# A change to a kernel

A Trainium2 kernel in raw Bass. Each change is traced through the code before it is run; then its result is given, and at the end why.

## The inputs

From the reference program:

~~~python
D_MODEL = 1024
BATCH = 1
SEQ = 2048
DEPTH = 1
EPS = 1e-6
HEAD_DIM = 64
GLA_HEADS = 4
GLA_DK = 48
GLA_DV = 96
GLA_WIDTH = GLA_HEADS * GLA_DV
GLA_GATE_RANK = 16
GLA_GATE_TEMP = 16.0
GLA_CHUNK = 64
LRU_WIDTH = 256
LRU_BLOCKS = 8
LRU_BLOCK = LRU_WIDTH // LRU_BLOCKS
LRU_C = 8.0
LRU_CONV = 4
SWA_HEADS = 6
SWA_WIDTH = SWA_HEADS * HEAD_DIM
DILATED_PATTERNS = ((128, 1), (512, 4), (2048, 16))
SWA_BLOCK = 128
ROPE_THETA = 500000.0
ROPE_DIM = HEAD_DIM // 4
MIX_WIDTH = GLA_WIDTH + LRU_WIDTH + SWA_WIDTH
FFN_DIM = 2816
FFN_CONV = 3
IN_SPLITS = (GLA_HEADS * GLA_DK, GLA_HEADS * GLA_DK, GLA_WIDTH, GLA_WIDTH, GLA_GATE_RANK,
             LRU_WIDTH, LRU_WIDTH, SWA_WIDTH, SWA_WIDTH, SWA_WIDTH)
IN_COLS = sum(IN_SPLITS)
kernel_name = 'hymba_style_gla_rglru_dilated_swa_trunk'
_drawn_inputs = setup_inputs
def setup_inputs(seed: int = 0) -> dict:
    key = jax.random.key(seed)
    ks = jax.random.split(key, 22)
    a0 = jax.random.uniform(ks[12], (DEPTH, LRU_WIDTH), jnp.float32, minval=0.9, maxval=0.999)
    a_base = a0 ** (1.0 / LRU_C)
    lru_lambda = jnp.log(a_base) - jnp.log1p(-a_base)
    return {
        'x': jax.random.normal(ks[0], (BATCH, SEQ, D_MODEL), jnp.float32),
        'norm_mix': _gain(ks[1], (DEPTH, D_MODEL)),
        'w_in': _normal(ks[2], (DEPTH, D_MODEL, IN_COLS), D_MODEL ** -0.5),
        'gla_w_gate': _normal(ks[3], (DEPTH, GLA_GATE_RANK, GLA_HEADS * GLA_DK), GLA_GATE_RANK ** -0.5),
        'gla_b_gate': _normal(ks[4], (DEPTH, GLA_HEADS * GLA_DK), 0.1),
        'gla_norm': _gain(ks[5], (DEPTH, GLA_DV)),
        'lru_conv_w': _normal(ks[6], (DEPTH, LRU_CONV, LRU_WIDTH), LRU_CONV ** -0.5),
        'lru_conv_b': _normal(ks[7], (DEPTH, LRU_WIDTH), 0.02),
        'lru_w_a': _normal(ks[8], (DEPTH, LRU_BLOCKS, LRU_BLOCK, LRU_BLOCK), LRU_BLOCK ** -0.5),
        'lru_b_a': _normal(ks[9], (DEPTH, LRU_WIDTH), 0.1),
        'lru_w_x': _normal(ks[10], (DEPTH, LRU_BLOCKS, LRU_BLOCK, LRU_BLOCK), LRU_BLOCK ** -0.5),
        'lru_b_x': _normal(ks[11], (DEPTH, LRU_WIDTH), 0.1),
        'lru_lambda': lru_lambda,
        'lru_norm': _gain(ks[13], (DEPTH, LRU_WIDTH)),
        'swa_norm': _gain(ks[14], (DEPTH, SWA_WIDTH)),
        'w_out': _normal(ks[15], (DEPTH, MIX_WIDTH, D_MODEL), MIX_WIDTH ** -0.5),
        'norm_ffn': _gain(ks[16], (DEPTH, D_MODEL)),
        'ffn_w_up': _normal(ks[17], (DEPTH, D_MODEL, 2 * FFN_DIM), D_MODEL ** -0.5),
        'ffn_conv_w': _normal(ks[18], (DEPTH, FFN_CONV, 2 * FFN_DIM), FFN_CONV ** -0.5),
        'ffn_conv_b': _normal(ks[19], (DEPTH, 2 * FFN_DIM), 0.02),
        'ffn_w_down': _normal(ks[20], (DEPTH, FFN_DIM, D_MODEL), FFN_DIM ** -0.5),
        'norm_final': _gain(ks[21], (D_MODEL,)),
    }
def setup_inputs(seed=0):
    import zlib
    import numpy as np
    out = dict(_drawn_inputs(seed))
    spreads = {}
    factors = {'gla_b_gate': 4.209, 'lru_b_a': 5.98, 'lru_b_x': 4.622, 'ffn_conv_b': 4.633}
    for name, (base, spread) in spreads.items():
        noise = np.random.default_rng([zlib.crc32(name.encode()), seed]).standard_normal(out[name].shape)
        drawn = base * np.exp(spread * noise) if base else spread * noise
        out[name] = __import__('jax').numpy.asarray(drawn.astype(out[name].dtype))
    for name, factor in factors.items():
        out[name] = (out[name] * factor).astype(out[name].dtype)
    return out
~~~

## The kernel

This version passes the check below. Parts that the changes do not touch are left out, as marked.

~~~python
from contextlib import ExitStack
import numpy as np
import concourse.bass as bass
from concourse import mybir
F32 = mybir.dt.float32
F32R = mybir.dt.float32r
BF16 = mybir.dt.bfloat16
ALU = mybir.AluOpType
ACT = mybir.ActivationFunctionType
AX = mybir.AxisListType
P = 128
D = 1024
KT = D // P
S = 2048
# ... lines 15 to 32 left out
def input_projection(nc, x_t, norm_gain, w_tiles, proj_t):
    with ExitStack() as ctx:
# ... lines 35 to 49 left out
        staged = sb("staged", [P, 2, NB])
# ... lines 51 to 93 left out
        def _(sp):
# ... lines 95 to 109 left out
            def store_first(n):
                sp.wait_ge(bank_free, 8 + n + 1)
                sp.dma_start(proj_t[n % 2][:, blk(n // 2)], staged[:, n % 2, :]).then_inc(stored[n % 2], 16)
            def store_tile(t):
                for b in range(BLOCKS):
                    sp.wait_ge(bank_free, BLOCKS * t + (8 + b + 1))
                    sp.dma_start(proj_t[t][:, blk(b)], staged[:, b % 2, :]).then_inc(stored[b % 2], 16)
# ... lines 117 to 194 left out
        def _(dve):
# ... lines 196 to 211 left out
            def drain(n, bank, b, use):
                dve.wait_ge(product_done, n + 1)
                dve.wait_ge(stored[bank % 2], 16 * (use + 1))
                dve.tensor_tensor(staged[:, bank % 2, :], banks[bank][:, :], rstd[:, blk(b)], ALU.mult).then_inc(bank_free, 1)
# ... lines 216 to 297 left out
def dilated_attention(nc, proj_t, rope, rotate, masks, ident, ident_bf, head_scales, o_scratch):
    with ExitStack() as ctx:
# ... lines 300 to 334 left out
        staged = sem("staged")
# ... lines 336 to 371 left out
        def _(pool):
# ... lines 373 to 383 left out
            for j, (pat, r, b) in enumerate(blocks):
# ... lines 385 to 389 left out
                if pat < 2:
                    prev = first - dil * SPAN if b else first
                    pool.tensor_copy(k_s[:, j % 2, :, 0:SPAN], tokens(1, prev, dil)).then_inc(staged, 1)
                    pool.tensor_copy(k_s[:, j % 2, :, SPAN:2 * SPAN], tokens(1, first, dil)).then_inc(staged, 1)
                else:
                    pool.tensor_copy(k_s[:, j % 2, :, 0:SPAN], tokens(1, first, dil)).then_inc(staged, 1)
                pool.tensor_copy(v_s[:, j % 2, :, :], tokens(2, first, dil)).then_inc(staged, 1)
        def staged_after(j, wide):
            return 3 * j + 3 if wide else 2 * j + (2 + PAIRED)
# ... lines 399 to 436 left out
                    stage_queries(j + 2)
            turned_odd(PAIRED + SINGLE - 1, 1, False, False)
        @block.vector
        def _(dve):
            dve.sem_inc(roped, 2)
            dve.sem_inc(times_sin, 2)
            for slot in range(2):
                dve.memset(v_tok[:, slot, :, :], 1.0).then_inc(v_ready, 1)
            with dve.Fori(0, BLOCKS) as i:
                for m in range(2 * GROUPS):
                    n = 2 * GROUPS * i + m
                    at = bass.ds(i * NB, NB)
                    dve.wait_ge(rotated, n + 1)
                    dve.wait_ge(roped, n + 1)
                    dve.tensor_tensor(rope_s[:, m % 2, :], s_bank[m % 2][:, :], cos_sin[:, 1, at], ALU.mult).then_inc(times_sin, 1)
                    dve.wait_ge(times_sin, n + 3)
                    dve.wait_ge(times_cos, n + 1)
                    dve.tensor_tensor(qkv[:, m // GROUPS, m % GROUPS, at], rope_c[:, m % 2, :], rope_s[:, m % 2, :],
                                      ALU.add).then_inc(roped, 1)
            def maxima(j, slot, wide, g, fresh):
                width = (2 if wide else 1) * SPAN
                dve.wait_ge(scores_ready, GROUPS * j + (g + 1))
                dve.tensor_reduce(o_sb[:, slot, NEG + 2 * g:NEG + 2 * g + 2],
                                  s_bank[g][:, 0:2 * width].rearrange("p (h k) -> p h k", h=2), AX.X, ALU.max,
                                  negate=True).then_inc(max_ready, 1)
            def turned_even(j, slot, wide, g, fresh):
                n = (4 if wide else 2) * SPAN
                dve.wait_ge(pt_done, GROUPS * j + (g + 1))
                if not fresh:
                    dve.wait_ge(o_done, j)
                dve.tensor_copy(probs_t[:, g, 0:n], t_bank[(slot + g) % 2][:, 0:n]).then_inc(pt_even, 1)
            def take_sums(j, slot):
                dve.wait_ge(o_done, j + 1)
                dve.tensor_copy(o_sb[:, slot, 0:NEG], o_bank[slot][:, 0:NEG]).then_inc(o_ready, 1)
            def take_v(j, slot):
                dve.wait_ge(vt_done, j + 1)
                dve.tensor_copy(v_tok[:, slot, :, 0:HD], v_bank[:, 0:HEADS * HD].rearrange("p (h d) -> p h d", h=HEADS)
                                ).then_inc(v_ready, 1)
            def start(j, slot, wide, fresh, uses):
                for g in range(GROUPS):
                    if g == 0 and uses:
                        dve.wait_ge(stored[slot], uses)
                    maxima(j, slot, wide, g, True)
                take_v(j, slot)
            def body(j, slot, wide, uses, last_fresh=False):
                if uses is not None:
                    dve.wait_ge(stored[slot], uses)
                maxima(j, slot, wide, 0, True)
                turned_even(j - 1, 1 - slot, wide, 0, last_fresh)
                maxima(j, slot, wide, 1, True)
                maxima(j, slot, wide, 2, True)
                turned_even(j - 1, 1 - slot, wide, 2, last_fresh)
                take_sums(j - 1, 1 - slot)
                take_v(j, slot)
            def finish(j, slot, wide):
                turned_even(j, slot, wide, 0, False)
                turned_even(j, slot, wide, 2, False)
                take_sums(j, slot)
            dve.wait_ge(v_ready, 2)
            start(0, 0, True, True, None)
            body(1, 1, True, None, True)
            with dve.Fori(0, PAIRED // 2 - 1) as i:
                body(2 * i + 2, 0, True, 16 * (i + 1))
                body(2 * i + 3, 1, True, 16 * (i + 1))
            finish(PAIRED - 1, 1, True)
            start(PAIRED, 0, False, False, 16 * (PAIRED // 2))
            body(PAIRED + 1, 1, False, 16 * (PAIRED // 2))
            with dve.Fori(0, SINGLE // 2 - 1) as i:
                body(2 * i + (PAIRED + 2), 0, False, 16 * (i + (PAIRED // 2 + 1)))
                body(2 * i + (PAIRED + 3), 1, False, 16 * (i + (PAIRED // 2 + 1)))
            finish(PAIRED + SINGLE - 1, 1, False)
        @block.tensor
        def _(pe):
            pe.wait_ge(consts_in, 16 * 6)
            pe.wait_ge(q_in, 16)
            pe.wait_ge(k_in, 16)
            with pe.Fori(0, BLOCKS) as i:
                for m in range(2 * GROUPS):
                    pe.wait_ge(times_sin, 2 * GROUPS * i + (m + 1))
                    pe.matmul(s_bank[m % 2][:, :], rot_w[:, :], qkv[:, m // GROUPS, m % GROUPS, bass.ds(i * NB, NB)],
# ... lines 517 to 523 stand in the diff
                ins.then_inc(vt_done, 1)
# ... lines 525 to 530 stand in the diff
                if wide:
                    at = mask[:, bass.ds(j, 1), :] if not isinstance(j, int) else mask[:, j:j + 1, :]
                else:
                    at = mask[:, 1:2, SPAN:2 * SPAN]
                for hh in range(2):
                    pe.matmul(s_bank[g][:, hh * width:(hh + 1) * width], idb[:, :], at.rearrange("p o k -> p (o k)"),
                              start=(hh == 0), stop=False, skip_group_check=True)
                for hh in range(2):
                    ins = pe.matmul(s_bank[g][:, hh * width:(hh + 1) * width], q_s[:, slot, g, hh, :],
                                    k_s[:, slot, g, 0:width], start=False, stop=(hh == 1), skip_group_check=True)
                ins.then_inc(scores_ready, 1)
            def turn_probs(j, slot, wide, g, fresh):
                pe.wait_ge(probs_ready, GROUPS * j + (g + 1))
                if g == 2:
                    pe.wait_ge(pt_even, 2 * j + 1)
                elif not fresh:
                    pe.wait_ge(pt_odd, j) if g == 0 else pe.wait_ge(pt_even, 2 * j)
                for c in range(4 if wide else 2):
                    ins = pe.transpose(t_bank[(slot + g) % 2][:, c * SPAN:(c + 1) * SPAN],
                                       probs[:, g, c * SPAN:(c + 1) * SPAN], idf[:, :])
                ins.then_inc(pt_done, 1)
            def sums(j, slot, wide, g):
                if g == 1:
                    pe.wait_ge(pt_odd, j + 1)
                else:
                    pe.wait_ge(pt_even, 2 * j + (1 if g == 0 else 2))
                if g == 0:
                    pe.wait_ge(v_ready, j + 3)
                for hh in range(2):
                    h = 2 * g + hh
                    out = o_bank[slot][:, h * OW:(h + 1) * OW]
                    if wide:
                        pe.matmul(out, probs_t[:, g, 2 * hh * SPAN:(2 * hh + 1) * SPAN], v_tok[:, 1 - slot, h, :], start=True, stop=False)
                        ins = pe.matmul(out, probs_t[:, g, (2 * hh + 1) * SPAN:(2 * hh + 2) * SPAN], v_tok[:, slot, h, :], start=False, stop=True)
                    else:
                        ins = pe.matmul(out, probs_t[:, g, hh * SPAN:(hh + 1) * SPAN], v_tok[:, slot, h, :], start=True, stop=True)
# ... lines 567 to 578 stand in the diff
                for g in range(GROUPS):
                    scores(j, slot, wide, g, fresh)
            def finish(j, slot, wide):
                for g in range(GROUPS):
                    turn_probs(j, slot, wide, g, False)
                    if g:
                        sums(j, slot, wide, g - 1)
                sums(j, slot, wide, GROUPS - 1)
            start(0, 0, True, True)
            body(1, 1, True, True)
            with pe.Fori(0, PAIRED // 2 - 1) as i:
                body(2 * i + 2, 0, True)
                body(2 * i + 3, 1, True)
            finish(PAIRED - 1, 1, True)
            start(PAIRED, 0, False, False)
            body(PAIRED + 1, 1, False)
            with pe.Fori(0, SINGLE // 2 - 1) as i:
                body(2 * i + (PAIRED + 2), 0, False)
                body(2 * i + (PAIRED + 3), 1, False)
            finish(PAIRED + SINGLE - 1, 1, False)
GH = 4
DK = 48
DV = 96
GP = GH // 2
CH = 128
CHUNKS = NB // CH
RANK = 16
TEMP = 16.0
LIMIT = 80.0 * TEMP
AW = GH * DV
def gated_linear_attention(nc, proj_t, gate_w, gate_b, chunk_starts, causal, ident, norm_gain, mix_t):
    with ExitStack() as ctx:
        used = []
        ctx.callback(free_semaphores, nc, used)
        def sb(name, shape, dt=F32):
            return ctx.enter_context(nc.sbuf_tensor("gl_" + name, shape, dt))
        def sem(name):
            used.append(nc.alloc_semaphore("gl_" + name))
            return used[-1]
        q_in = sb("q_in", [P, 2, GP, NB])
        k_in = sb("k_in", [P, 2, GP, NB])
        v_in = sb("v_in", [P, 2, 3, NB])
        low_rank = sb("low_rank", [RANK, 2, NB])
        w_gate = sb("w_gate", [RANK, GP, P])
        b_gate = sb("b_gate", [P, GP])
        starts = sb("starts", [P, NB])
        keep = sb("keep", [P, 2, CH], mybir.dt.uint32)
        idf = sb("idf", [P, P])
        gain = sb("gain", [P, 3])
        eps = sb("eps", [P, 1])
        z = sb("z", [P, GP, NB])
        z_abs = sb("z_abs", [P, GP, NB])
        log_g = sb("log_g", [P, GP, NB])
        cum = sb("cum", [P, GP, NB])
        to_mid = sb("to_mid", [P, GP, NB])
        to_end = sb("to_end", [P, GP, NB])
        to_border = sb("to_border", [P, GP, NB])
        e_mid = sb("e_mid", [P, GP, NB])
        e_mid_inv = sb("e_mid_inv", [P, GP, NB])
        e_cum = sb("e_cum", [P, GP, NB])
        q_mid = sb("q_mid", [P, GP, NB])
        k_mid = sb("k_mid", [P, GP, NB])
        q_start = sb("q_start", [P, GP, NB])
        k_end = sb("k_end", [P, GP, NB])
        qk_border = sb("qk_border", [P, GP, NB])
        v_tok = sb("v_tok", [P, 2, AW])
        k_tok = sb("k_tok", [P, 2, GP, P])
        scores = sb("scores", [P, 2, GH, CH])
        state = sb("state", [P, 2, GP, DV])
        o_all = sb("o_all", [P, S // CH, AW])
        square = sb("square", [P, AW * 4])
        ss = sb("ss", [P, S // CH * GH])
        rstd = sb("rstd", [P, S // CH * GH])
        o_n = sb("o_n", [P, CHUNKS, AW])
        gate_r = sb("gate_r", [P, 3, S])
        def bank(name):
            return ctx.enter_context(nc.psum_tensor("gl_bank_" + name, [P, NB], F32))
        z_bank, v_bank, k_bank, st_bank = bank("z"), bank("v"), bank("k"), bank("st")
        s_bank = [bank(f"s{i}") for i in range(2)]
        o_bank = [bank(f"o{i}") for i in range(2)]
        consts_in = sem("consts_in")
        zeroed = sem("zeroed")
        loaded = [sem(f"loaded{i}") for i in range(2)]
        r_loaded = sem("r_loaded")
        z_ready = sem("z_ready")
# ... lines 664 to 1923 left out
~~~

## The check

Each version is built for the chip and then run in the instruction-level simulator with its race detector on. The run must end, and the outputs must be finite and agree with the reference within bounds. A version can fail by a data race, a semaphore race, a deadlock, NaN or inf, wrong values, a read of memory that it has not written, or a refusal by the build. The simulator fills memory that was never written with NaN and refuses most reads of bytes that still belong to an earlier tile. The race detector takes semaphore waits and drains, with what follows from them, as order. Queue order serves between TensorE's matmuls and transposes, except in the row-tile case below; on another engine it does not order a compute instruction's write after an earlier compute instruction's read, whatever the distance. It also counts as data races, when nothing orders them, two engines on one PSUM bank and 32-partition quadrant, reads included; two matmuls from different row tiles of one tiling mode into one bank and quadrant; and two Pool instructions in which different Q7 cores both read or both write the same 16 partitions, the cores being counted from each operand's start partition. A wait on an engine's compute instruction covers its earlier compute instructions. Most reads of SBUF or PSUM bytes last written under another tensor's name are refused, padding included.

## Change 1, to the kernel above

~~~diff
--- before.py
+++ after.py
@@ -517,7 +517,6 @@
                               start=True, stop=True).then_inc(rotated, 1)
             pe.wait_ge(times_sin, 2 + 2 * GROUPS * BLOCKS)
             def turn_v(j, slot, wide):
-                pe.wait_ge(staged, staged_after(j, wide))
                 pe.wait_ge(v_ready, j + 2)
                 for g in range(GROUPS):
                     ins = pe.transpose(v_bank[:, g * SPAN:(g + 1) * SPAN], v_s[:, slot, g, :], idf[:, :])
@@ -525,6 +524,7 @@
             def scores(j, slot, wide, g, fresh):
                 width = (2 if wide else 1) * SPAN
                 if g == 0:
+                    pe.wait_ge(staged, staged_after(j, wide))
                     pe.wait_ge(q_staged, 2 * j + 2)
                 if not fresh:
                     pe.wait_ge(probs_ready, GROUPS * j + (g - 2))
@@ -567,12 +567,12 @@
                 if g == GROUPS - 1:
                     ins.then_inc(o_done, 1)
             def body(j, slot, wide, last_fresh=False):
-                turn_v(j, slot, wide)
                 for g in range(GROUPS):
                     scores(j, slot, wide, g, False)
                     turn_probs(j - 1, 1 - slot, wide, g, last_fresh)
                     if g:
                         sums(j - 1, 1 - slot, wide, g - 1)
+                turn_v(j, slot, wide)
                 sums(j - 1, 1 - slot, wide, GROUPS - 1)
             def start(j, slot, wide, fresh):
                 turn_v(j, slot, wide)
~~~

### Trace

1. The diff, hunk by hunk.
 - Hunk 1 deletes `pe.wait_ge(staged, staged_after(j, wide))` from `turn_v`. It touches semaphore `staged` and the reads of `v_s[:, slot, g, :]`.
 - Hunk 2 adds the same wait to `scores`, under `if g == 0:`, before the `q_staged` wait.
 - Hunk 3 moves `turn_v(j, slot, wide)` in PE's `body` from the front to after the group loop, before the last `sums`. It touches `v_bank`, `vt_done` and `v_ready`. `start` appears as context and still begins with `turn_v`.

2. Count of `staged`. With `pat < 2`, Pool increments after two `k_s` copies and one `v_s` copy, so block j ends at 3j+3 and `staged_after(0, True)` is 3. The `v_s` copy is the last of the three. For single blocks it is 2j+2+PAIRED, which fits 3·PAIRED + 2·(j−PAIRED) + 2. The moved wait has the right value for both `k_s` and `v_s`.

3. Does `body` still order its `turn_v` behind the `v_s` copy? For j=1, slot 1: `scores(1, 1, True, 0, False)` waits for `staged` 6, and `turn_v` is later on the same PE stream. For j=2 the value is 9. A middle trip, j=10, waits for 33 before its transposes. The read after Pool's write is therefore ordered in `body`, closed by the new line in `scores`.

4. Can the later `turn_v` deadlock against DVE? At j=1, PE's `turn_v` needs `v_ready` 3: two from the memsets and one from `take_v(0, 0)` in DVE's `start`. PE then runs `sums(0, 0, True, 2)`, which posts `o_done`. DVE's `body(1, ...)` takes `take_sums(0, 0)` on `o_done` 1, then `take_v(1, 1)` on `vt_done` 2. PE issues both producers without waiting for those two DVE instructions. The same holds at j=2, with `v_ready` 4 coming from `take_v(1, 1)`. `sums(j - 1, ..., 0)` asks for `v_ready` j+2, produced by `take_v(j - 1)`, whose transposes were issued in the previous trip. No cycle appears in the printed lines.

5. `v_bank` and `v_tok`. `turn_v(j)` overwrites `v_bank` after `v_ready` j+2, so `take_v(j-1)` has finished reading. `take_v(j)` writes `v_tok` slot j%2 after `take_sums(j-1)` saw `o_done` j, which covers the `sums` that read the slot. Both close.

6. Reuse of `v_s`. Pool's copy for j+2 must follow the transposes of j. Formerly these stood before `scores(j)`, so a wait on `scores_ready` would have covered them; now only `vt_done` or something later would. Pool's waits at the head of its loop are left out, so this stays undecided and carries no weight.

7. What orders `turn_v` in `start`? `start(0, 0, True, True)` calls `turn_v` first, before any `scores`. The waits PE has passed are `consts_in`, `q_in`, `k_in`, the rope loop's `times_sin`, then `times_sin` at 2 + 2·GROUPS·BLOCKS, then `v_ready` 2. The last is met by DVE's two `memset` instructions on `v_tok`. None of these is an increment by Pool's `v_s` copy, which posts only `staged`.
 So PE's `pe.transpose(v_bank[...], v_s[:, slot, g, :], idf[:, :])` for slot 0 has no order with Pool's `pool.tensor_copy(v_s[:, j % 2, :, :], tokens(2, first, dil))` at j=0. The wait for 3 now comes after these transposes. The Trainium skill's architecture page says engines run in parallel and synchronize only through semaphores; TensorE program order does not bring in Pool.

8. The second `start`, `start(PAIRED, 0, False, False)`, has the same hole. `finish(PAIRED - 1, ...)` waits on probabilities and `v_ready`, which at most cover block PAIRED−1. Pool's `v_s` copy for PAIRED has no printed order with the transposes there; stale values of block PAIRED−2 could be read.

9. How it shows. At j=0 PE needs only DVE's `times_sin` and memsets, while Pool makes two `k_s` copies before the `v_s` one. PE may well read slot 0 before any write, giving unwritten bytes or another tensor's, hence NaN or wrong values. That depends on timing and on address reuse, which are not printed. The missing order exists on every schedule.

10. Forecast. The hole in `start` is certain; step 6 is only possible. The unordered pair on `v_s` slot 0, Pool write against PE read, should be reported as a data race. The nearest rival is NaN from memory not yet written.

Verdict before the run: it fails with a data race (chance of passing: 3 in 100).

### Result

The version failed with a data race.

~~~text
RaceCondition: Single-core race (core 0)
WRITE(at_v_s) without proper synchronization with prior op READ(at_v_s) which is PE instruction #2241, but this WRITE is only synchronized with PE instructions through #2240.
Prior Instruction I-2912 :  PE Matmult wait:S[at_v_ready]>=2 out=[dt.float32@at_v_set:[[512, 128], [1, 128]]] in=[dt.float32@at_idf_set:[[128, 128], [1, 128]], dt.float32@at_v_s_set:[[768, 128], [1, 128]]] start_tensor_calc=True stop_tensor_calc=True is_transpose=True tile_size=(128, 128) tile_position=(0, 0) 
Current Instruction I-1478 :  PL TensorCopy out=[dt.float32@at_v_s_set:[[768, 128], [1, 384]]] in=[dt.float32@at_qkv_set+12288:[[18432, 128], [2048, 3], [1, 128]]]  update:S[at_staged]++1
~~~

## Trying a fix

Step 7 found this fault. PE #2241 is `start`'s first transpose, with `wait:S[at_v_ready]>=2`; Pool's `at_v_s` write of block 0 is ordered only after #2240. `start` needs the `staged` wait. Step 6's reuse of `v_s`, resting likely on `scores_ready`, needs a `vt_done` wait on Pool.

~~~diff
--- before.py
+++ after.py
@@ -394,4 +394,6 @@
                 else:
                     pool.tensor_copy(k_s[:, j % 2, :, 0:SPAN], tokens(1, first, dil)).then_inc(staged, 1)
+                if j > 1:
+                    pool.wait_ge(vt_done, j - 1)
                 pool.tensor_copy(v_s[:, j % 2, :, :], tokens(2, first, dil)).then_inc(staged, 1)
         def staged_after(j, wide):
@@ -576,4 +578,5 @@
                 sums(j - 1, 1 - slot, wide, GROUPS - 1)
             def start(j, slot, wide, fresh):
+                pe.wait_ge(staged, staged_after(j, wide))
                 turn_v(j, slot, wide)
                 for g in range(GROUPS):
~~~

Both `start` calls now wait for 3 and 3·PAIRED+3-1 increments of `staged`, so block 0 and block PAIRED are copied before their transposes. Pool's copy for j waits for j-1 increments of `vt_done`, which ends with `turn_v(j - 2)`; that call needs nothing from Pool's block j, so no cycle appears. The wait is harmless if a left-out line already has it. What remains is a left-out instruction that relied on the old place of `turn_v`. Chance of passing: 88 in 100.

The patched version passed the check.

The run confirms that the `staged` wait in `start` orders block 0; the patched version was not run on a chip. That wait cures the fault and keeps all of the change, though the one in `scores` at g = 0 then repeats it in `start`. The `vt_done` wait rests on a guess at Pool's left-out lines: no run tested it alone, so it may be more order than needed.

## Why change 1 failed

The deciding rule is in the Trainium skill's architecture overview: engines run in parallel and synchronize only through semaphores, and unsynced concurrent access is a real hazard. In the passing kernel the deleted wait, `staged` 3 at j = 0, held the transposes behind the third staging copy. On a chip, block 0's transposes could take bytes not yet staged, so a chip could compute from wrong values too (not run).

The trace in hindsight. Step 7 decided it and holds: in `start` no wait already passed is "an increment by Pool's `v_s` copy". Recounted, `staged` 3, 6, 9 and 33 for j = 0, 1, 2 and 10 hold.

The second hole, in step 8 at `start(PAIRED, ...)`, was not reported separately; the patched version closes it, since `start` there first waits for 3·PAIRED + 2.

Step 6 stays undecided for the change by itself: the patched version brings its own `vt_done` wait, so its pass does not show whether Pool's left-out waits would have been enough. The pass does bear out step 4 on deadlock for that order in `body`. Step 9's NaN was not what the run met.

To carry over. When a semaphore wait is moved from one helper to another, check every caller of the old helper, prologues such as `start` included, for a call that still reads the buffer before the new place of the wait.
